# A change to a kernel

A Trainium2 kernel in Tile for eight cores. Each change is traced through the code before it is run; then its result is given, and at the end why.

## The inputs

From the reference program:

~~~python
D_MODEL = 1024
BATCH = 1
SEQ = 1024
DEPTH = 1
D_CONV = D_MODEL // 2
D_POOL = D_MODEL // 2
D_SC = D_MODEL // 2
CONV_A_K = 31
SC_K = 3
POOL_WINDOWS = (2, 4, 8, 16)
N_POOL_GROUPS = len(POOL_WINDOWS)
POOL_GROUP_DIM = D_POOL // N_POOL_GROUPS
POOL_OUT_DIM = D_MODEL // N_POOL_GROUPS
MAX_WINDOW = max(POOL_WINDOWS)
N_BRANCH = 3
PROJ_SPLITS = (D_CONV, 2 * D_CONV, 2 * D_CONV + D_POOL, 2 * D_CONV + D_POOL + D_SC,
               2 * D_CONV + D_POOL + 2 * D_SC, 2 * D_CONV + D_POOL + 3 * D_SC)
D_IN_PROJ = 2 * D_CONV + D_POOL + 3 * D_SC + N_BRANCH * D_MODEL
N_MEM = 256
XATTN_HEADS = 4
XATTN_HEAD_DIM = D_MODEL // XATTN_HEADS
MOE_GROUPS = 4
EXPERTS_PER_GROUP = 4
N_EXPERTS = MOE_GROUPS * EXPERTS_PER_GROUP
EXPERT_TOP_K = 2
D_EXPERT = D_MODEL // 4
EPS = 1e-6
kernel_name = "hybrid_gated_conv_pool_shortconv_hiermoe"
~~~

The reference program's inputs, by name, type and shape, before any split over the cores:

~~~text
x: bfloat16 [1, 1024, 1024]
mem: bfloat16 [1, 256, 1024]
norm_mix_g: bfloat16 [1, 1024]
w_in: bfloat16 [1, 1024, 6144]
conv_a_w: bfloat16 [1, 31, 512]
conv_a_b: bfloat16 [1, 512]
ln_a_g: bfloat16 [1, 512]
ln_a_b: bfloat16 [1, 512]
w_a_out: bfloat16 [1, 512, 1024]
w_pool_grp: bfloat16 [1, 4, 128, 256]
pool_scale: bfloat16 [1, 1024]
conv_c_w: bfloat16 [1, 3, 512]
w_c_out: bfloat16 [1, 512, 1024]
w_o: bfloat16 [1, 1024, 1024]
norm_x_g: bfloat16 [1, 1024]
norm_mem_g: bfloat16 [1, 1024]
w_xq: bfloat16 [1, 1024, 1024]
w_xkv: bfloat16 [1, 1024, 2048]
w_xo: bfloat16 [1, 1024, 1024]
norm_ffn_g: bfloat16 [1, 1024]
w_rg: bfloat16 [1, 1024, 4]
b_rg: bfloat16 [1, 4]
w_re: bfloat16 [1, 1024, 16]
b_re: bfloat16 [1, 16]
w_e_gate: bfloat16 [1, 16, 1024, 256]
w_e_up: bfloat16 [1, 16, 1024, 256]
w_e_down: bfloat16 [1, 16, 256, 1024]
norm_f_g: bfloat16 [1024]
~~~

## The kernel

This version passes the check below.

~~~python
from contextlib import ExitStack
from concourse import mybir, bass
from concourse.replica_groups import get_cc_xor_peer_info
AF = mybir.ActivationFunctionType
OP = mybir.AluOpType
AX = mybir.AxisListType
F32 = mybir.dt.float32
F16 = mybir.dt.float16
BF = mybir.dt.bfloat16
GROUPS = [list(range(8))]
P = 128
HALO = 32
NT = P + HALO
CAP = 48
EPS = 1e-6
QORD = (0, 2, 1, 3)
WARM0 = 9
WARM1 = 6
WARM2 = 8
WARM3 = 4
def input_shard_spec():
    return {}
def kernel(tc, ins, outs):
    nc = tc.nc
    pid = nc.sync.partition_id()
    pid_v = nc.vector.partition_id()
    V, S, G, T = nc.vector, nc.scalar, nc.gpsimd, nc.tensor
    x = ins["x"][0]
    w_in = ins["w_in"][0]
    with ExitStack() as stack:
        per = stack.enter_context(tc.sbuf_pool(name="per", bufs=1))
        wst = stack.enter_context(tc.sbuf_pool(name="wst", bufs=7))
        tmp = stack.enter_context(tc.sbuf_pool(name="tmp", bufs=2))
        pp = stack.enter_context(tc.psum_pool(name="ps", bufs=6))
        pt = stack.enter_context(tc.psum_pool(name="pt", bufs=2))
        ET = mybir.EngineType
        order = ExitStack()
        order.enter_context(tc.manual_schedule(engines={ET.PE, ET.DVE, ET.Activation, ET.Pool}))
        collectives = ExitStack()
        phase = ExitStack()
        cur_pool = [phase.enter_context(tc.sbuf_pool(name="early", bufs=1))]
        def tile(shape, dt, name, tag=None):
            return cur_pool[0].tile(shape, dt, name=name, tag=tag or name)
        def keep(shape, dt, name):
            return per.tile(shape, dt, name=name, tag=name)
        def hl(shape, name):
            return tmp.tile(shape, F16, name=name, tag="hl", bufs=6)
        def big(shape, name, dt=F32):
            return tmp.tile(shape, dt, name=name, tag="b4", bufs=5)
        def psum(shape, dt=F32):
            return pp.tile(shape, dt, name="mm", tag="mm")
        def psum_t(shape, dt=F32):
            return pt.tile(shape, dt, name="tr", tag="tr")
        def stream(shape):
            return wst.tile(shape, BF, name="wchunk", tag="wchunk")
        def load_half(t, w, c0, o0):
            nc.sync.dma_start(out=t[:, :, o0:o0 + 256], in_=w[:, c0:c0 + 256].rearrange("(k p) c -> p k c", p=P))
        def load_chunk(w, c0):
            t = stream([P, 8, 512])
            nc.sync.dma_start(out=t[:], in_=w[:, c0:c0 + 512].rearrange("(k p) c -> p k c", p=P))
            return t
        def bc(ap, n, axis):
            sh = list(ap.shape)
            sh.insert(axis, n)
            return ap.unsqueeze(axis).to_broadcast(sh)
        x_tok = tile([P, 1024], BF, "x_tok")
        nc.sync.dma_start(out=x_tok[:], in_=x[bass.ds(pid * P, P), :])
        x_hal = tile([HALO, 1024], BF, "x_hal")
        nc.sync.dma_start(out=x_hal[:], in_=x[bass.ds(((pid + 7) % 8) * P + (P - HALO), HALO), :])
        vec_at = {}
        def load_vecs(t, names, eng):
            row = 0
            for name, n in names:
                src = ins[name]
                if name == "conv_c_w":
                    src = src[0].rearrange("k (a b) -> (k a) b", b=P)
                else:
                    src = src.rearrange("o (a b) -> (o a) b", b=P)
                eng.dma_start(out=t[row:row + n, :], in_=src)
                vec_at[name] = (t, row)
                row += n
        vec_1 = keep([24, P], BF, "vec_1")
        load_vecs(vec_1, (("norm_mix_g", 8), ("conv_a_b", 4), ("conv_c_w", 12)), nc.scalar)
        vec_b = keep([124, P], BF, "vec_b")
        nc.scalar.dma_start(out=vec_b[:], in_=ins["conv_a_w"][0].rearrange("k (a b) -> (k a) b", b=P))
        wv = stream([P, 8, 512])
        wg = stream([P, 8, 512])
        for o0 in (0, 256):
            load_half(wv, w_in, o0, o0)
            load_half(wg, w_in, 512 + o0, o0)
        wu = load_chunk(w_in, 1024)
        wcx = load_chunk(w_in, 1536)
        wcc_w = load_chunk(w_in, 2560)
        mem_t = tile([P, 2, 1024], BF, "mem_t")
        nc.sync.dma_start(out=mem_t[:], in_=ins["mem"][0].rearrange("(a p) d -> p a d", p=P))
        wkv = tile([P, 8, 2, P], BF, "wkv")
        for j in range(2):
            nc.sync.dma_start(
                out=wkv[:, :, j, :],
                in_=ins["w_xkv"][0][:, bass.ds(pid * P + j * 1024, P)].rearrange("(k p) c -> p k c", p=P))
        wcb = load_chunk(w_in, 2048)
        dum = keep([P, 512], BF, "dum")
        V.memset(dum[:], 0.0)
        act0 = keep([P, 1], F32, "act0")
        S.activation(act0[:], dum[:, 0:1], AF.Tanh)
        def warm(n):
            ps = psum_t([P, 512])
            for _ in range(n):
                T.matmul(ps[:], dum[:, 0:P], dum[:], start=True, stop=True)
        idf = keep([P, P], F32, "idf")
        V.memset(idf[:], 1.0)
        G.affine_select(out=idf[:], in_=idf[:], pattern=[[-1, P]], compare_op=OP.is_equal, fill=0.0, base=0,
                        channel_multiplier=1)
        jp1 = keep([P, 16], F32, "jp1")
        G.iota(jp1[:], pattern=[[1, 16]], base=1, channel_multiplier=0, allow_small_or_imprecise_dtypes=True)
        vec_2 = keep([40, P], BF, "vec_2")
        load_vecs(vec_2, (("norm_mem_g", 8), ("pool_scale", 8), ("ln_a_g", 4), ("ln_a_b", 4), ("norm_x_g", 8),
                          ("norm_ffn_g", 8)), nc.gpsimd)
        kv = tile([P, 8, 1024], F16, "kv")
        ccx = collectives.enter_context(tc.collective(replica_groups=GROUPS, shared_outs=[kv[:]], sems=1))
        rsx = keep([P, 2], F32, "rsx")
        V.memset(rsx[:], 1.0)
        nhalf = keep([P, 2], F32, "nhalf")
        V.memset(nhalf[:], -0.5)
        ones = keep([P, P], F32, "ones")
        V.memset(ones[:], 1.0)
        mtab = keep([P, 8], F32, "mtab")
        V.memset(mtab[:], 1.0)
        V.memset(mtab[:, 0:1], 0.0)
        idb = keep([P, P], BF, "idb")
        V.tensor_copy(idb[:], idf[:])
        idh = keep([P, P], F16, "idh")
        V.tensor_copy(idh[:], idf[:])
        mask = keep([P, 1], F32, "mask")
        warm(WARM0)
        def pow_mhalf(ap):
            G.tensor_tensor(ap, ap, nhalf[:ap.shape[0], 0:ap.shape[1]], OP.pow)
        vcols = {}
        def vec_cols(t, n):
            ps = psum_t([P, n], BF)
            T.transpose(ps[:], t[:], idb[:n, :n])
            v = keep([P, n], F32, f"vcol{n}")
            V.tensor_copy(v[:], ps[:])
            vcols[id(t)] = v
        def cols(name, i, n):
            t, r = vec_at[name]
            return vcols[id(t)][:, r + i:r + i + n]
        vec_cols(vec_1, 24)
        h_hi = tile([P, 8, NT], F16, "h_hi")
        h_lo = tile([P, 8, NT], F16, "h_lo")
        sq = big([P, 1024], "sq")
        S.activation(sq[:], x_tok[:], AF.Square, accum_out=rsx[:, 0:1])
        sqh = big([P, 1024], "sqh")
        V.scalar_tensor_tensor(sqh[:HALO], x_hal[:], 1.0, x_hal[:], OP.mult, OP.mult, accum_out=rsx[:HALO, 1:2])
        V.tensor_scalar(rsx[:], rsx[:], 1.0 / 1024, EPS, OP.mult, OP.add)
        pow_mhalf(rsx[:])
        xT = keep([P, 8, P], BF, "xT")
        xps = []
        for hf in range(2):
            ps = psum([P, 4, NT], BF)
            for k in range(4):
                c = (hf * 4 + k) * P
                T.transpose(ps[:, k, HALO:NT], x_tok[:, c:c + P], idb[:])
                T.transpose(ps[:, k, 0:HALO], x_hal[:, c:c + P], idb[:HALO, :HALO])
            xps.append(ps)
        h1s = []
        def times_g(q):
            h1 = big([P, 2, NT], "h1")
            V.tensor_tensor(h1[:], xps[q // 2][:, (q % 2) * 2:(q % 2) * 2 + 2], bc(cols("norm_mix_g", q * 2, 2), NT, 2),
                            OP.mult)
            h1s.append(h1)
        V.tensor_copy(mask[:], mtab[:, bass.ds(pid_v, 1)])
        times_g(0)
        V.tensor_tensor(rsx[:, 1:2], rsx[:, 1:2], mask[:], OP.mult)
        dgx = keep([P, NT], F32, "dgx")
        V.tensor_scalar(dgx[:, HALO:], idf[:], rsx[:, 0:1], None, OP.mult)
        V.tensor_scalar(dgx[:HALO, 0:HALO], idf[:HALO, :HALO], rsx[:HALO, 1:2], None, OP.mult)
        times_g(1)
        times_g(2)
        psr = psum_t([P, NT])
        T.matmul(psr[:, HALO:], ones[:], dgx[:, HALO:], start=True, stop=True)
        T.matmul(psr[:, 0:HALO], ones[:HALO, :], dgx[:HALO, 0:HALO], start=True, stop=True)
        rb = keep([P, NT], F32, "rb")
        S.copy(rb[:], psr[:])
        for q in range(4):
            sl = slice(q * 2, q * 2 + 2)
            h1 = h1s[q]
            V.tensor_tensor(h1[:], h1[:], bc(rb[:], 2, 1), OP.mult)
            if q == 0:
                times_g(3)
            S.copy(h_hi[:, sl, :], h1[:])
            V.tensor_tensor(h_lo[:, sl, :], h1[:], h_hi[:, sl, :], OP.subtract)
        for hf in range(2):
            S.copy(xT[:, hf * 4:hf * 4 + 4, :], xps[hf][:, :, HALO:])
        def proj(out, w, c0, lo=0):
            for k in range(8):
                T.matmul(out, w[:, k, c0:c0 + P], h_hi[:, k, lo:], start=(k == 0), stop=False)
                T.matmul(out, w[:, k, c0:c0 + P], h_lo[:, k, lo:], start=False, stop=(k == 7))
        def proj_multi(pss, o, w, cs, first, lo):
            for k in range(8):
                for src in (h_hi, h_lo):
                    for ps, c in zip(pss, cs):
                        T.matmul(ps[:, o, lo:], w[:, k, c * P:c * P + P], src[:, k, lo:],
                                 start=(first and k == 0 and src is h_hi), stop=(k == 7 and src is h_lo),
                                 skip_group_check=True)
        wconv = keep([P, 124], F32, "wconv")
        imask = keep([P, 1], F32, "imask")
        V.tensor_scalar(imask[:], mask[:], -1.0, 1.0, OP.mult, OP.add)
        invc = keep([P, 4, 16], F32, "invc")
        for g, w in enumerate((2, 4, 8, 16)):
            V.tensor_scalar(invc[:, g, :], jp1[:], float(w), None, OP.min)
        V.reciprocal(invc[:], invc[:])
        for g, w in enumerate((2, 4, 8, 16)):
            V.tensor_scalar(invc[:, g, :], invc[:, g, :], -1.0 / w, imask[:], OP.add, OP.mult)
        for g, w in enumerate((2, 4, 8, 16)):
            V.tensor_scalar(invc[:, g, :], invc[:, g, :], 1.0 / w, None, OP.add)
        a_sb = tile([P, 4, NT], F32, "a_sb")
        acv = tile([P, 4, P], F32, "acv")
        def tap(c, k):
            w = wconv[:, k * 4 + c:k * 4 + c + 1]
            src = a_sb[:, c, HALO - 30 + k:HALO - 30 + k + P]
            if c < 2:
                if k == 0:
                    V.tensor_scalar(acv[:, c, :], src, w, cols("conv_a_b", c, 1), OP.mult, OP.add)
                else:
                    V.scalar_tensor_tensor(acv[:, c, :], src, w, acv[:, c, :], OP.mult, OP.add)
            elif k == 0:
                S.activation(acv[:, c, :], src, AF.Identity, scale=w, bias=cols("conv_a_b", c, 1))
            else:
                pr = tmp.tile([P, P], F32, name="cpr", tag="cpr", bufs=6)
                S.activation(pr[:], src, AF.Copy, scale=w)
                G.tensor_tensor(acv[:, c, :], acv[:, c, :], pr[:], OP.add)
        taps_v = [(c, k) for k in range(31) for c in (0, 1)]
        taps_p = [(c, k) for k in range(31) for c in (2, 3)]
        def fill(nv, np_):
            for taps, n in ((taps_p, np_), (taps_v, nv)):
                for c, k in taps[:n]:
                    tap(c, k)
                del taps[:n]
        for cp in ((0, 1), (2, 3)):
            pss = [psum([P, 2, NT]) for _ in cp]
            proj_multi(pss, 0, wv, cp, True, 2)
            proj_multi(pss, 1, wg, cp, False, 2)
            if cp[0] == 0:
                ps = psum_t([P, 124], BF)
                T.transpose(ps[:], vec_b[:], idb[:124, :124])
                V.tensor_scalar(wconv[:], ps[:], 0.5, None, OP.mult)
            else:
                fill(16, 0)
            for c, ps in zip(cp, pss):
                tg = tmp.tile([P, NT], F32, name="tg", tag="tg")
                S.activation(tg[:, 2:], ps[:, 1, 2:], AF.Tanh, scale=0.5)
                V.scalar_tensor_tensor(a_sb[:, c, 2:], tg[:, 2:], 1.0, ps[:, 0, 2:], OP.add, OP.mult)
        u = tile([P, 4, NT], F32, "u")
        PL = HALO - 16
        for g in range(0, 4, 2):
            ps = psum([P, 2, NT])
            proj(ps[:, 0, PL:], wu, g * P, PL)
            proj(ps[:, 1, PL:], wu, (g + 1) * P, PL)
            fill(8, 5)
            S.copy(u[:, g:g + 2, PL:], ps[:, :, PL:])
        vec_cols(vec_2, 40)
        rm = keep([P, 2], F32, "rm")
        for a in range(2):
            sqm = big([P, 1024], "sqm")
            S.activation(sqm[:], mem_t[:, a, :], AF.Square, accum_out=rm[:, a:a + 1])
        wcc = keep([P, 12], F32, "wcc")
        V.tensor_scalar(wcc[:], cols("conv_c_w", 0, 12), 2.0, None, OP.mult)
        cc = tile([P, 4, NT], F32, "cc")
        CL = HALO - 2
        lev = []
        for c in range(4):
            ps = psum([P, 2, NT])
            proj(ps[:, 0, CL:], wcx, c * P, CL)
            proj(ps[:, 1, CL:], wcc_w, c * P, CL)
            step = 1 << c
            cur = lev[-1] if lev else u
            nxt = tile([P, 4 - c, NT], F32, f"lev{c}")
            st = PL + 2 * step - 1
            off = 1 if lev else 0
            G.tensor_tensor(nxt[:, :, st:NT], cur[:, off:, st:NT], cur[:, off:, st - step:NT - step], OP.add)
            lev.append(nxt)
            if c == 0:
                V.tensor_scalar(rm[:], rm[:], 1.0 / 1024, EPS, OP.mult, OP.add)
                pow_mhalf(rm[:])
            fill(5, 3)
            if c == 1:
                dgm = keep([P, 2, P], F32, "dgm")
                for a in range(2):
                    V.tensor_scalar(dgm[:, a, :], idf[:], rm[:, a:a + 1], None, OP.mult)
            cx = tmp.tile([P, NT], F32, name="cx", tag="cx")
            S.copy(cx[:, CL:], ps[:, 0, CL:])
            V.tensor_tensor(cc[:, c, CL:], cx[:, CL:], ps[:, 1, CL:], OP.mult)
        m_hi = tile([P, 8, 256], F16, "m_hi")
        m_lo = tile([P, 8, 256], F16, "m_lo")
        psb = psum([P, 4, P])
        m1s = []
        def mem_lo(q4):
            sl = slice(q4 * 2, q4 * 2 + 2)
            V.tensor_tensor(m_lo[:, sl, :], m1s[q4][:], m_hi[:, sl, :], OP.subtract)
        for q4 in range(4):
            ps = psum([P, 2, 256], BF)
            for k in range(2):
                for a in range(2):
                    c = (q4 * 2 + k) * P
                    T.transpose(ps[:, k, a * P:(a + 1) * P], mem_t[:, a, c:c + P], idb[:])
            m1 = big([P, 2, 256], "m1")
            V.tensor_tensor(m1[:], ps[:], bc(cols("norm_mem_g", q4 * 2, 2), 256, 2), OP.mult)
            m1s.append(m1)
            if q4:
                mem_lo(q4 - 1)
            S.copy(m_hi[:, q4 * 2:q4 * 2 + 2, :], m1[:])
            fill(0, 3)
            proj(psb[:, q4, :], wcb, q4 * P, HALO)
        mem_lo(3)
        psr = psum_t([P, 256])
        for a in range(2):
            T.matmul(psr[:, a * P:(a + 1) * P], ones[:], dgm[:, a, :], start=True, stop=True)
        rbm = keep([P, 256], F32, "rbm")
        S.copy(rbm[:], psr[:])
        kv_my = tile([P, 1024], F16, "kv_my")
        ps = psum([P, 256])
        for k in range(8):
            T.matmul(ps[:], wkv[:, k, 0, :], m_hi[:, k, :], start=(k == 0), stop=False)
            T.matmul(ps[:], wkv[:, k, 0, :], m_lo[:, k, :], start=False, stop=(k == 7))
        fill(3, 4)
        kf = tile([P, 256], F32, "kf")
        V.tensor_tensor(kf[:], ps[:], rbm[:], OP.mult)
        S.copy(kv_my[:, 0:256], kf[:])
        V.tensor_tensor(kv_my[:, 256:512], kf[:], kv_my[:, 0:256], OP.subtract)
        ps = psum([P, 2, P])
        for a in range(2):
            for k in range(8):
                T.matmul(ps[:, a, :], m_hi[:, k, a * P:(a + 1) * P], wkv[:, k, 1, :], start=(k == 0), stop=False)
                T.matmul(ps[:, a, :], m_lo[:, k, a * P:(a + 1) * P], wkv[:, k, 1, :], start=False, stop=(k == 7))
        fill(4, 3)
        for a in range(2):
            S.activation(kv_my[:, 512 + a * P:512 + (a + 1) * P], ps[:, a, :], AF.Copy, scale=rm[:, a:a + 1])
            V.scalar_tensor_tensor(kv_my[:, 768 + a * P:768 + (a + 1) * P], ps[:, a, :], rm[:, a:a + 1],
                                   kv_my[:, 512 + a * P:512 + (a + 1) * P], OP.mult, OP.subtract)
        inc = ccx.remote_dma_broadcast_einops(kv[:], kv_my[:], remote_sem=ccx.sems[0], repeat="R p c -> S p R c")
        ccx.wait_inc(ccx.sems[0], inc, acquire=[kv[:]])
        collectives.close()
        gt = tile([P, 24, P], F32, "gt")
        ps2 = keep([P, 8], F32, "ps2")
        V.tensor_scalar(ps2[:], cols("pool_scale", 0, 8), 2.0, None, OP.mult)
        lnh = keep([P, 8], F32, "lnh")
        V.tensor_scalar(lnh[:], cols("ln_a_g", 0, 8), 0.5, None, OP.mult)
        def gate_tile(ps, wch, j):
            proj(ps[:, j, :], wch, j * P, HALO)
        def gate_evac(i, ps):
            sl = slice(i * 4, i * 4 + 4)
            S.activation(gt[:, sl, :], ps[:], AF.Tanh, scale=0.5)
            if i in (2, 3):
                b = bc(ps2[:, i * 4 - 8:i * 4 - 4], P, 2)
                V.scalar_tensor_tensor(gt[:, sl, :], gt[:, sl, :], 1.0, b, OP.add, OP.mult)
        def short_conv():
            ccv = tile([P, 4, P], F32, "ccv")
            for c in range(4):
                for k in range(3):
                    w = wcc[:, k * 4 + c:k * 4 + c + 1]
                    src = cc[:, c, CL + k:CL + k + P]
                    if k == 0:
                        V.tensor_scalar(ccv[:, c, :], src, w, None, OP.mult)
                    else:
                        V.scalar_tensor_tensor(ccv[:, c, :], src, w, ccv[:, c, :], OP.mult, OP.add)
            V.tensor_tensor(ccv[:], ccv[:], psb[:], OP.mult)
            c_hi = tile([P, 4, P], F16, "c_hi")
            c_lo = tile([P, 4, P], F16, "c_lo")
            S.copy(c_hi[:], ccv[:])
            V.tensor_tensor(c_lo[:], ccv[:], c_hi[:], OP.subtract)
            return c_hi, c_lo
        def pool_diff():
            pm = tile([P, 4, P], F32, "pm")
            for g, w in enumerate((2, 4, 8, 16)):
                V.scalar_tensor_tensor(pm[:, g, 16:], lev[g][:, 0, HALO + 16:], 1.0 / w, u[:, g, HALO + 16:],
                                       OP.mult, OP.subtract)
                V.tensor_tensor(pm[:, g, 0:16], lev[g][:, 0, HALO:HALO + 16], invc[:, g, :], OP.mult)
            V.tensor_tensor(pm[:, :, 0:16], pm[:, :, 0:16], u[:, :, HALO:HALO + 16], OP.subtract)
            p_hi = tile([P, 4, P], F16, "p_hi")
            p_lo = tile([P, 4, P], F16, "p_lo")
            S.copy(p_hi[:], pm[:])
            V.tensor_tensor(p_lo[:], pm[:], p_hi[:], OP.subtract)
            return p_hi, p_lo
        for i in (2, 3, 4, 5):
            wch = load_chunk(w_in, 3072 + i * 512)
            ps = psum([P, 4, P])
            for j in range(4):
                gate_tile(ps, wch, j)
            if i == 2:
                fill(5, 6)
            elif i == 3:
                p_hi, p_lo = pool_diff()
                fill(0, 6)
            elif i == 4:
                c_hi, c_lo = short_conv()
                fill(62, 62)
            gate_evac(i, ps)
        wp = keep([P, 4, 256], BF, "wp")
        nc.sync.dma_start(out=wp[:], in_=ins["w_pool_grp"][0].rearrange("g p c -> p g c"))
        wc = stream([P, 4, 1024])
        nc.sync.dma_start(out=wc[:], in_=ins["w_c_out"][0].rearrange("(k p) c -> p k c", p=P))
        wg0 = load_chunk(w_in, 3072)
        wg1 = load_chunk(w_in, 3072 + 512)
        wa = stream([P, 4, 1024])
        nc.sync.dma_start(out=wa[:], in_=ins["w_a_out"][0].rearrange("(k p) c -> p k c", p=P))
        mg = keep([P, 8, P], F32, "mg")
        mt = big([P, 8, P], "mt")
        for hf in range(2):
            ps = psum([P, 4, P])
            for j in range(4):
                d = hf * 4 + j
                g = d // 2
                T.matmul(ps[:, j, :], wp[:, g, (d % 2) * P:(d % 2 + 1) * P], p_hi[:, g, :], start=True, stop=False)
                T.matmul(ps[:, j, :], wp[:, g, (d % 2) * P:(d % 2 + 1) * P], p_lo[:, g, :], start=False, stop=True)
            V.tensor_tensor(mg[:, hf * 4:hf * 4 + 4, :], gt[:, 8 + hf * 4:12 + hf * 4, :], ps[:], OP.mult)
        def mm_tiles(pss, wsel, hi, lo, ks, tiles, first, last):
            for d in tiles:
                for src in (hi, lo):
                    for k in ks:
                        T.matmul(pss[d // 4][:, d % 4, :], wsel(d, k), src[:, k, :],
                                 start=(first and d % 4 == 0 and src is hi and k == ks[0]),
                                 stop=(last and src is lo and k == ks[-1]), skip_group_check=True)
        def branch_mms(wb, hi, lo, evac):
            pss = [psum([P, 4, P]) for _ in range(2)]
            for q in QORD:
                mm_tiles(pss, lambda d, k: wb[:, k, d * P:(d + 1) * P], hi, lo, range(4), (2 * q, 2 * q + 1), True, True)
                evac(q, slice(2 * q, 2 * q + 2), pss[q // 2][:, (q % 2) * 2:(q % 2) * 2 + 2, :])
        def add_branch(g0):
            def evac(q, sl, ps):
                V.scalar_tensor_tensor(mt[:, sl, :], gt[:, g0 + 2 * q:g0 + 2 * q + 2, :], 1.0, ps, OP.add, OP.mult)
                V.tensor_tensor(mg[:, sl, :], mg[:, sl, :], mt[:, sl, :], OP.add)
            return evac
        branch_mms(wc, c_hi, c_lo, add_branch(16))
        asq = big([P, 4, P], "asq")
        S.activation(asq[:], acv[:], AF.Square)
        ps = psum_t([P, 2])
        for c in range(4):
            T.matmul(ps[:, 0:1], acv[:, c, :], ones[:, 0:1], start=(c == 0), stop=(c == 3))
        for c in range(4):
            T.matmul(ps[:, 1:2], asq[:, c, :], ones[:, 0:1], start=(c == 0), stop=(c == 3))
        mv = keep([P, 2], F32, "mv")
        V.tensor_scalar(mv[:], ps[:], 1.0 / 512, None, OP.mult)
        lr = keep([P, 2], F32, "lr")
        V.tensor_tensor(lr[:, 0:1], mv[:, 0:1], mv[:, 0:1], OP.mult)
        V.tensor_tensor(lr[:, 0:1], mv[:, 1:2], lr[:, 0:1], OP.subtract)
        V.tensor_scalar(lr[:, 0:1], lr[:, 0:1], 0.0, EPS, OP.max, OP.add)
        pow_mhalf(lr[:, 0:1])
        V.tensor_tensor(lr[:, 1:2], lr[:, 0:1], mv[:, 0:1], OP.mult)
        dga = keep([P, 2, P], F32, "dga")
        for i in range(2):
            V.tensor_scalar(dga[:, i, :], idf[:], lr[:, i:i + 1], None, OP.mult)
        psg = psum([P, 4, P])
        for j in range(3):
            gate_tile(psg, wg0, j)
        ps = psum_t([P, 2, P])
        for i in range(2):
            T.matmul(ps[:, i, :], ones[:], dga[:, i, :], start=True, stop=True)
        gate_tile(psg, wg0, 3)
        gate_evac(0, psg)
        V.tensor_tensor(acv[:], acv[:], bc(ps[:, 0, :], 4, 1), OP.mult)
        V.tensor_tensor(acv[:], acv[:], bc(ps[:, 1, :], 4, 1), OP.subtract)
        ath = big([P, 4, P], "ath")
        for c in range(4):
            S.activation(ath[:, c, :], acv[:, c, :], AF.Tanh, scale=lnh[:, c:c + 1], bias=lnh[:, 4 + c:5 + c])
            V.tensor_scalar(acv[:, c, :], acv[:, c, :], cols("ln_a_g", c, 1), cols("ln_a_b", c, 1), OP.mult, OP.add)
        V.scalar_tensor_tensor(acv[:], ath[:], 1.0, acv[:], OP.add, OP.mult)
        a_hi = tile([P, 4, P], F16, "a_hi")
        a_lo = tile([P, 4, P], F16, "a_lo")
        S.copy(a_hi[:], acv[:])
        V.tensor_tensor(a_lo[:], acv[:], a_hi[:], OP.subtract)
        psg = psum([P, 4, P])
        for j in range(4):
            gate_tile(psg, wg1, j)
        gate_evac(1, psg)
        order.close()
        order.enter_context(tc.manual_schedule(engines={ET.PE}))
        def load2(w):
            return [load_chunk(w, 0), load_chunk(w, 512)]
        wo = load2(ins["w_o"][0])
        wq = load2(ins["w_xq"][0])
        wxo = load2(ins["w_xo"][0])
        wr = keep([P, 8, 20], BF, "wr")
        nc.sync.dma_start(out=wr[:, :, 0:4], in_=ins["w_rg"][0].rearrange("(k p) c -> p k c", p=P))
        nc.sync.dma_start(out=wr[:, :, 4:20], in_=ins["w_re"][0].rearrange("(k p) c -> p k c", p=P))
        br_t = keep([P, 20], BF, "br_t")
        nc.sync.dma_start(out=br_t[:, 0:4], in_=ins["b_rg"][0:1, :].to_broadcast([P, 4]))
        nc.sync.dma_start(out=br_t[:, 4:20], in_=ins["b_re"][0:1, :].to_broadcast([P, 16]))
        weg = stream([P, 2, 8, 256])
        weu = stream([P, 2, 8, 256])
        wed = stream([P, 2, 2, 1024])
        for j in range(2):
            for t, n in ((weg, "w_e_gate"), (weu, "w_e_up"), (wed, "w_e_down")):
                nc.sync.dma_start(out=t[:, j], in_=ins[n][0][bass.ds(pid + 8 * j, 1)].rearrange("o (k p) c -> p (o k) c", p=P))
        gf = keep([P, 1024], BF, "gf")
        nc.sync.dma_start(out=gf[:], in_=ins["norm_f_g"][:].unsqueeze(0).to_broadcast([P, 1024]))
        mg_hi, mg_lo = hl([P, 8, P], "mg_hi"), hl([P, 8, P], "mg_lo")
        def last_branch(q, sl, ps):
            add_branch(0)(q, sl, ps)
            S.copy(mg_hi[:, sl, :], mg[:, sl, :])
            V.tensor_tensor(mg_lo[:, sl, :], mg[:, sl, :], mg_hi[:, sl, :], OP.subtract)
        branch_mms(wa, a_hi, a_lo, last_branch)
        def mm1024(w2, hi, lo, evac, mid=None, parts=None):
            pss = [psum([P, 4, P]) for _ in range(2)]
            wsel = lambda d, k: w2[d // 4][:, k, (d % 4) * P:(d % 4 + 1) * P]
            mm_tiles(pss, wsel, hi, lo, (0, 1), range(8), True, False)
            if parts:
                parts()
            mm_tiles(pss, wsel, hi, lo, (4, 5), range(8), False, False)
            if mid:
                mid()
            for q in QORD:
                mm_tiles(pss, wsel, hi, lo, (2, 3, 6, 7), (2 * q, 2 * q + 1), False, True)
                evac(q, slice(2 * q, 2 * q + 2), pss[q // 2][:, (q % 2) * 2:(q % 2) * 2 + 2, :])
        def rms_col(sq, name, post):
            ps = psum_t([P, 1])
            for k in range(8):
                T.matmul(ps[:], sq[:, k, :], ones[:, 0:1], start=(k == 0), stop=(k == 7))
            r = keep([P, 1], F32, name)
            V.tensor_scalar(r[:], ps[:], 1.0 / 1024, EPS, OP.mult, OP.add)
            pow_mhalf(r[:])
            post(r)
        x1T = keep([P, 8, P], F32, "x1T")
        hx_hi, hx_lo = hl([P, 8, P], "hx_hi"), hl([P, 8, P], "hx_lo")
        sq1 = big([P, 8, P], "sq1")
        xg1 = big([P, 8, P], "xg1")
        def evac_x1(q, sl, ps):
            V.scalar_tensor_tensor(x1T[:, sl, :], ps, 0.25, xT[:, sl, :], OP.mult, OP.add)
            V.tensor_tensor(xg1[:, sl, :], x1T[:, sl, :], bc(cols("norm_x_g", q * 2, 2), P, 2), OP.mult)
            S.copy(hx_hi[:, sl, :], xg1[:, sl, :])
            V.tensor_tensor(hx_lo[:, sl, :], xg1[:, sl, :], hx_hi[:, sl, :], OP.subtract)
            S.activation(sq1[:, sl, :], x1T[:, sl, :], AF.Square)
        mm1024(wo, mg_hi, mg_lo, evac_x1)
        q_hi = hl([P, 8, P], "q_hi")
        q_lo = hl([P, 8, P], "q_lo")
        r1 = keep([P, 1], F32, "r1s")
        nr1 = keep([P, 1], F32, "nr1")
        def r1_post(r):
            V.tensor_scalar(r1[:], r[:], 1.0 / 16, None, OP.mult)
            V.tensor_scalar(nr1[:], r[:], -1.0 / 16, None, OP.mult)
        def evac_q(q, sl, ps):
            S.copy(q_hi[:, sl, :], ps)
            V.tensor_tensor(q_lo[:, sl, :], ps, q_hi[:, sl, :], OP.subtract)
        mm1024(wq, hx_hi, hx_lo, evac_q, mid=lambda: rms_col(sq1, "r1", r1_post))
        prob = big([P, 4, 256], "prob")
        nmx = keep([P, 4], F32, "nmx")
        den = keep([P, 4], F32, "den")
        pr = hl([P, 4, 256], "pr_hi"), hl([P, 4, 256], "pr_lo")
        pT = hl([P, 8, P], "pT_hi"), hl([P, 8, P], "pT_lo")
        o_hi, o_lo = hl([P, 8, P], "o_hi"), hl([P, 8, P], "o_lo")
        def scores(h):
            hs = slice(h, h + 1)
            ps = psum([P, 256])
            n = 0
            for qt, c0 in ((q_hi, 0), (q_hi, 256), (q_lo, 0)):
                for k in range(2):
                    r = 2 * h + k
                    T.matmul(ps[:], qt[:, r, :], kv[:, r, c0:c0 + 256], start=(n == 0), stop=(n == 5))
                    n += 1
            V.tensor_reduce(nmx[:, hs], ps[:], AX.X, OP.max)
            V.tensor_scalar(nmx[:, hs], nmx[:, hs], nr1[:], None, OP.mult)
            S.activation(prob[:, h, :], ps[:], AF.Exp, bias=nmx[:, hs], scale=r1[:], accum_out=den[:, hs])
            V.reciprocal(den[:, hs], den[:, hs])
            S.activation(pr[0][:, h, :], prob[:, h, :], AF.Copy, scale=den[:, hs])
            V.scalar_tensor_tensor(pr[1][:, h, :], prob[:, h, :], den[:, hs], pr[0][:, h, :], OP.mult, OP.subtract)
        def prob_t(h):
            for t in range(2):
                ph = psum_t([P, 2, P], F16)
                for a in range(2):
                    T.transpose(ph[:, a, :], pr[t][:, h, a * P:(a + 1) * P], idh[:])
                if t == 0:
                    V.tensor_copy(pT[t][:, 2 * h:2 * h + 2, :], ph[:])
                else:
                    S.copy(pT[t][:, 2 * h:2 * h + 2, :], ph[:])
        def pv(h):
            ps = psum([P, 2, P])
            first = True
            for t, c0 in ((0, 512), (0, 768), (1, 512)):
                for j in range(2):
                    for a in range(2):
                        T.matmul(ps[:, j, :], kv[:, 2 * h + j, c0 + a * P:c0 + (a + 1) * P], pT[t][:, 2 * h + a, :],
                                 start=first, stop=(t == 1 and a == 1), skip_group_check=True)
                        first = False
            sl = slice(2 * h, 2 * h + 2)
            S.copy(o_hi[:, sl, :], ps[:])
            V.tensor_tensor(o_lo[:, sl, :], ps[:], o_hi[:, sl, :], OP.subtract)
        for h in QORD:
            scores(h)
        prob_t(0)
        prob_t(2)
        pv(0)
        prob_t(1)
        pv(2)
        prob_t(3)
        pv(1)
        grw = keep([P, 8, 20], F32, "grw")
        V.tensor_tensor(grw[:], wr[:], bc(cols("norm_ffn_g", 0, 8), 20, 2), OP.mult)
        utri = keep([P, P], BF, "utri")
        V.memset(utri[:], 1.0)
        G.affine_select(out=utri[:], in_=utri[:], pattern=[[1, P]], compare_op=OP.is_ge, fill=0.0, base=0,
                        channel_multiplier=-1)
        slot_i = keep([P, CAP], F32, "slot_i")
        G.iota(slot_i[:], pattern=[[1, CAP]], base=1, channel_multiplier=0, allow_small_or_imprecise_dtypes=True)
        x2T = keep([P, 8, P], F32, "x2T")
        xg2 = hl([P, 8, P], "xg2")
        sq2 = big([P, 8, P], "sq2")
        def evac_x2(q, sl, ps):
            V.tensor_tensor(x2T[:, sl, :], ps, x1T[:, sl, :], OP.add)
            S.activation(sq2[:, sl, :], x2T[:, sl, :], AF.Square)
            V.tensor_tensor(xg2[:, sl, :], x2T[:, sl, :], bc(cols("norm_ffn_g", q * 2, 2), P, 2), OP.mult)
        mm1024(wxo, o_hi, o_lo, evac_x2, parts=lambda: pv(3))
        phase.close()
        late = ExitStack()
        cur_pool[0] = late.enter_context(tc.sbuf_pool(name="late", bufs=1, reuse_waits="tile"))
        x2h = tile([P, 8, P], F16, "x2h")
        G.tensor_copy(x2h[:], x2T[:])
        psl = psum([P, 20])
        for k in range(8):
            T.matmul(psl[:], x2T[:, k, :], grw[:, k, :], start=(k == 0), stop=(k == 7))
        r2 = keep([P, 1], F32, "r2s")
        rms_col(sq2, "r2", lambda r: V.tensor_copy(r2[:], r[:]))
        pstt = psum_t([P, 8, P], F16)
        for k in range(8):
            T.transpose(pstt[:, k, :], xg2[:, k, :], idh[:])
        t_tok = tile([P, 8, P], BF, "t_tok")
        S.activation(t_tok[:], pstt[:], AF.Copy, scale=r2[:])
        warm(WARM1)
        lg = tile([P, 20], F32, "lg")
        V.scalar_tensor_tensor(lg[:], psl[:], r2[:], br_t[:], OP.mult, OP.add)
        gmx = tile([P, 1], F32, "gmx")
        V.tensor_reduce(gmx[:], lg[:, 0:4], AX.X, OP.max)
        gpen = tile([P, 4], F32, "gpen")
        V.tensor_scalar(gpen[:], lg[:, 0:4], gmx[:], -1.0e30, OP.is_lt, OP.mult)
        le = tile([P, 16], F32, "le")
        V.tensor_tensor(le[:].rearrange("p (g e) -> p g e", g=4), lg[:, 4:20].rearrange("p (g e) -> p g e", g=4),
                        bc(gpen[:], 4, 2), OP.add)
        top = tile([P, 8], F32, "top")
        V.max(top[:], le[:])
        sel = tile([P, 16], BF, "sel")
        V.tensor_scalar(sel[:], le[:], top[:, 1:2], None, OP.is_ge)
        ps = psum([P, 16])
        T.matmul(ps[:], utri[:], sel[:], start=True, stop=True)
        rk = tile([P, 2, 8], F32, "rk")
        V.tensor_tensor(rk[:].rearrange("p a b -> p (a b)"), ps[:], sel[:], OP.mult)
        perm = tile([P, 2, 8, 64], BF, "perm")
        G.memset(perm[:, :, :, CAP:64], 0.0)
        xsj = [tile([P, 8, 8, CAP], BF, f"xs{j}") for j in range(2)]
        xrj = [tile([P, 8, 8, CAP], BF, f"xr{j}", f"xr_fa{j}") for j in range(2)]
        with tc.collective(replica_groups=GROUPS, shared_outs=[t[:] for t in xrj], sems=2) as ccx:
            incs = []
            for j in range(2):
                V.tensor_tensor(perm[:, j, :, 0:CAP], bc(slot_i[:], 8, 1), bc(rk[:, j, :], CAP, 2), OP.is_equal)
                for k in range(8):
                    ps = psum([P, 8, CAP])
                    T.matmul(ps[:], t_tok[:, k, :], perm[:, j, :, 0:CAP], start=True, stop=True)
                    if k % 2:
                        S.copy(xsj[j][:, :, k, :], ps[:])
                    else:
                        V.tensor_copy(xsj[j][:, :, k, :], ps[:])
                incs.append(ccx.remote_dma_broadcast_einops(
                    xrj[j][:].rearrange("p r k c -> p r (k c)"), xsj[j][:].rearrange("p r k c -> p r (k c)"),
                    remote_sem=ccx.sems[j], rearrange="R p S f -> S p R f"))
            for j in range(2):
                ccx.wait_inc(ccx.sems[j], incs[j], acquire=[xrj[j][:]], expected_ns=4000)
        ngm = tile([P, 2], F32, "ngm")
        V.tensor_scalar(ngm[:, 0:1], gmx[:], -1.0, None, OP.mult)
        V.tensor_scalar(ngm[:, 1:2], top[:, 0:1], -1.0, None, OP.mult)
        gex = tile([P, 4], F32, "gex")
        gsm = tile([P, 1], F32, "gsm")
        S.activation(gex[:], lg[:, 0:4], AF.Exp, bias=ngm[:, 0:1], accum_out=gsm[:])
        e2 = tile([P, 1], F32, "e2")
        S.activation(e2[:], top[:, 1:2], AF.Exp, bias=ngm[:, 1:2])
        ee = tile([P, 16], F32, "ee")
        S.activation(ee[:], le[:], AF.Exp, bias=ngm[:, 1:2])
        V.scalar_tensor_tensor(e2[:], e2[:], 1.0, gsm[:], OP.add, OP.mult)
        V.reciprocal(e2[:], e2[:])
        gate = tile([P, 2, 8], F32, "gate")
        gv = gate[:].rearrange("p a b -> p (a b)")
        V.scalar_tensor_tensor(gv, ee[:], e2[:], sel[:], OP.mult, OP.mult)
        V.tensor_scalar(gv, gv, 0.5, None, OP.mult)
        pg = tile([P, 8, 2, 64], BF, "pg")
        for j in range(2):
            G.tensor_tensor(pg[:, :, j, :], perm[:, j], bc(gate[:, j, :], 64, 2), OP.mult)
        wT = tile([P, 8, P], BF, "wT")
        warm(WARM2)
        ps = psum_t([P, 8, P], BF)
        for r in range(8):
            T.transpose(ps[:, r, :], pg[:, r].rearrange("p j c -> p (j c)"), idb[:])
        V.tensor_copy(wT[:], ps[:])
        aT = tile([P, 2, 2, 8, 64], BF, "aT")
        G.memset(aT[:], 0.0)
        for j in range(2):
            for f in range(2):
                pg_ = psum([P, 8, CAP])
                pu_ = psum([P, 8, CAP])
                for w, o in ((weg, pg_), (weu, pu_)):
                    for k in range(8):
                        T.matmul(o[:], w[:, j, k, f * P:(f + 1) * P], xrj[j][:, :, k, :], start=(k == 0), stop=(k == 7))
                th = tmp.tile([P, 8, CAP], F32, name="th", tag="th")
                S.activation(th[:], pg_[:], AF.Tanh, scale=0.5)
                V.scalar_tensor_tensor(th[:], th[:], 1.0, pg_[:], OP.add, OP.mult)
                V.tensor_tensor(aT[:, j, f, :, 0:CAP], th[:], pu_[:], OP.mult)
        ND = 4
        DW = 1024 // ND
        y2 = [tile([P, 2, 8, DW], BF, f"y{i}", f"y_fa{i}") for i in range(2)]
        yq = [y2[i // 2][:, i % 2] for i in range(ND)]
        yr = [tile([P, 8, DW], BF, f"yr{i}") for i in range(ND)]
        n = 0
        with tc.collective(replica_groups=GROUPS, shared_outs=[t[:] for t in yr], sems=ND) as ccx:
            incs = []
            for i in range(ND):
                for r in range(0, 8, 2):
                    ps = psum([P, 2, DW])
                    for rr in range(2):
                        for f in range(2):
                            for j in range(2):
                                T.matmul(ps[64 * j:64 * j + 64, rr, :], aT[:, j, f, r + rr, :],
                                         wed[:, j, f, i * DW:(i + 1) * DW], start=(f == 0), stop=(f == 1))
                    if n % 2:
                        S.copy(yq[i][:, r:r + 2], ps[:])
                    else:
                        V.tensor_copy(yq[i][:, r:r + 2], ps[:])
                    n += 1
                incs.append(ccx.remote_dma_broadcast_einops(
                    yr[i][:], yq[i], remote_sem=ccx.sems[i], rearrange="R p S d -> S p R d"))
            for i in range(ND):
                ccx.wait_inc(ccx.sems[i], incs[i], acquire=[yr[i][:]], expected_ns=2000)
        pso = []
        ssf = tile([P, ND], F32, "ssf")
        for i in range(ND):
            ps = psum([P, DW])
            for j in range(DW // P):
                T.matmul(ps[:, j * P:(j + 1) * P], x2h[:, i * (DW // P) + j, :], idh[:], start=(j == 0), stop=False,
                         skip_group_check=True)
            pso.append(ps)
            if i == 0:
                warm(WARM3)
        for i in range(ND):
            ps = pso[i]
            for r in range(8):
                T.matmul(ps[:], wT[:, r, :], yr[i][:, r, :], start=False, stop=(r == 7), skip_group_check=True)
            sqf = big([P, DW], "sqf")
            S.activation(sqf[:], ps[:], AF.Square, accum_out=ssf[:, i:i + 1])
        rf = tile([P, 1], F32, "rf")
        V.tensor_reduce(rf[:], ssf[:], AX.X, OP.add)
        V.tensor_scalar(rf[:], rf[:], 1.0 / 1024, EPS, OP.mult, OP.add)
        pow_mhalf(rf[:])
        fin = [tile([P, 512], BF, f"fin{hf}") for hf in range(2)]
        fa = [tile([P, 7, 512], BF, f"fa{hf}", f"xr_fa{hf}") for hf in range(2)]
        for t in fa:
            for r in range(7):
                G.memset(t[:, r, :], 0.0)
        ov = outs[0][0].rearrange("(r p) d -> p r d", p=P)
        with tc.collective(replica_groups=GROUPS, shared_outs=[t[:] for t in fa], sems=2) as ccx:
            for hf in range(2):
                for i in range(2):
                    d0 = i * DW
                    V.scalar_tensor_tensor(fin[hf][:, d0:d0 + DW], pso[hf * 2 + i][:], rf[:],
                                           gf[:, hf * 512 + d0:hf * 512 + d0 + DW], OP.mult, OP.mult)
            for arm in tc.SwitchCoreId([ET.Pool]):
                rank = arm.logical % 8
                if rank:
                    to = get_cc_xor_peer_info(arm.logical, rank, node_id_4=arm.node_id_4)
                    for hf in range(2):
                        ccx.remote_dma(fa[hf][:, rank - 1, :], fin[hf][:], remote_sem=ccx.sems[hf], pid=to.peer_pid,
                                       routing_id=to.peer_routing_id, dma_engine_mask=to.peer_dma_mask)
                else:
                    ccx.wait_entry_barrier(synchronizes=[t[:] for t in fa])
                    inc = sum(get_cc_xor_peer_info(arm.logical + r, r, node_id_4=arm.node_id_4).peer_dma_mask.bit_count()
                              for r in range(1, 8))
                    for hf in range(2):
                        ccx.wait_inc(ccx.sems[hf], inc, acquire=[fa[hf][:]])
        for hf, eng in enumerate((nc.sync, nc.scalar)):
            ds = slice(hf * 512, hf * 512 + 512)
            eng.dma_start(out=ov[:, 0, ds], in_=fin[hf][:])
            eng.dma_start(out=ov[:, 1:8, ds], in_=fa[hf][:])
        late.close()
        order.close()
~~~

## The check

Each version is built for the chip and then run in the instruction-level simulator with its race detector on. The run must end, and the outputs must be finite and agree with the reference within bounds. A version can fail by a data race, a semaphore race, a deadlock, NaN or inf, wrong values, a read of memory that it has not written, or a refusal by the build. The simulator fills memory that was never written with NaN and refuses most reads of bytes that still belong to an earlier tile. Tile gives a tile its slot at its first write; tiles of one tag take their slots in the order in which the code first writes them, while other ready work may be reordered; a deadlock over slots is found when the kernel is built. The race detector takes semaphore waits and drains, with what follows from them, as order. Queue order serves between TensorE's matmuls and transposes, except in the row-tile case below; on another engine it does not order a compute instruction's write after an earlier compute instruction's read, whatever the distance. It also counts as data races, when nothing orders them, two engines on one PSUM bank and 32-partition quadrant, reads included; two matmuls from different row tiles of one tiling mode into one bank and quadrant; and two Pool instructions in which different Q7 cores both read or both write the same 16 partitions, the cores being counted from each operand's start partition. A wait on an engine's compute instruction covers its earlier compute instructions. Most reads of SBUF or PSUM bytes last written under another tensor's name are refused, padding included.

## Change 1, to the kernel above

~~~diff
--- before.py
+++ after.py
@@ -11,7 +11,7 @@
 P = 128
 HALO = 32
 NT = P + HALO
-CAP = 48
+CAP = 40
 EPS = 1e-6
 QORD = (0, 2, 1, 3)
 WARM0 = 9
@@ -612,8 +612,6 @@
         phase.close()
         late = ExitStack()
         cur_pool[0] = late.enter_context(tc.sbuf_pool(name="late", bufs=1, reuse_waits="tile"))
-        x2h = tile([P, 8, P], F16, "x2h")
-        G.tensor_copy(x2h[:], x2T[:])
         psl = psum([P, 20])
         for k in range(8):
             T.matmul(psl[:], x2T[:, k, :], grw[:, k, :], start=(k == 0), stop=(k == 7))
@@ -640,11 +638,13 @@
         V.tensor_scalar(sel[:], le[:], top[:, 1:2], None, OP.is_ge)
         ps = psum([P, 16])
         T.matmul(ps[:], utri[:], sel[:], start=True, stop=True)
+        psn = psum_t([1, 16])
+        T.matmul(psn[:], utri[:, P - 1:P], sel[:], start=True, stop=True)
         rk = tile([P, 2, 8], F32, "rk")
         V.tensor_tensor(rk[:].rearrange("p a b -> p (a b)"), ps[:], sel[:], OP.mult)
         perm = tile([P, 2, 8, 64], BF, "perm")
         G.memset(perm[:, :, :, CAP:64], 0.0)
-        xsj = [tile([P, 8, 8, CAP], BF, f"xs{j}") for j in range(2)]
+        xsj = [tile([P, 8, 8, CAP], BF, f"xs{j}", f"xs_fa{j}") for j in range(2)]
         xrj = [tile([P, 8, 8, CAP], BF, f"xr{j}", f"xr_fa{j}") for j in range(2)]
         with tc.collective(replica_groups=GROUPS, shared_outs=[t[:] for t in xrj], sems=2) as ccx:
             incs = []
@@ -687,6 +687,51 @@
         for r in range(8):
             T.transpose(ps[:, r, :], pg[:, r].rearrange("p j c -> p (j c)"), idb[:])
         V.tensor_copy(wT[:], ps[:])
+        most = tile([1, 2], F32, "most")
+        V.tensor_reduce(most[:, 0:1], psn[:], AX.X, OP.max)
+        over = tile([1, 1], mybir.dt.int32, "over")
+        V.tensor_scalar(over[:], most[:, 0:1], CAP + 0.5, None, OP.is_gt)
+        flag = nc.values_load(over[:], min_val=0, max_val=1)
+        with tc.If(flag > 0):
+            left = tile([P, 16], F32, "left")
+            V.scalar_tensor_tensor(left[:], rk[:].rearrange("p a b -> p (a b)"), CAP + 0.5, gv, OP.is_gt, OP.mult)
+            dgo = tile([P, P], F32, "dgo")
+            V.tensor_scalar(dgo[:], idf[:], r2[:], None, OP.mult)
+            ps = psum_t([P, P])
+            T.matmul(ps[:], ones[:], dgo[:], start=True, stop=True)
+            rb2 = tile([P, P], F32, "rb2")
+            V.tensor_copy(rb2[:], ps[:])
+            ao = tile([P, 2, P], BF, "ao")
+            ho = tile([P, 2, 2, P], F32, "ho")
+            to_ = tile([P, 2, P], F32, "to")
+            gb = tile([P, P], F32, "gb")
+            for e in range(16):
+                wge, wue, wde = stream([P, 8, 256]), stream([P, 8, 256]), stream([P, 2, 1024])
+                for t, n in ((wge, "w_e_gate"), (wue, "w_e_up"), (wde, "w_e_down")):
+                    nc.sync.dma_start(out=t[:], in_=ins[n][0][e].rearrange("(k p) c -> p k c", p=P))
+                V.tensor_scalar(dgo[:], idf[:], left[:, e:e + 1], None, OP.mult)
+                ps = psum_t([P, P])
+                T.matmul(ps[:], ones[:], dgo[:], start=True, stop=True)
+                V.tensor_copy(gb[:], ps[:])
+                for i, w in enumerate((wge, wue)):
+                    ps = psum([P, 2, P])
+                    for f in range(2):
+                        for k in range(8):
+                            T.matmul(ps[:, f, :], w[:, k, f * P:(f + 1) * P], xg2[:, k, :], start=(k == 0), stop=(k == 7))
+                    V.tensor_tensor(ho[:, i], ps[:], bc(rb2[:], 2, 1), OP.mult)
+                S.activation(to_[:], ho[:, 0], AF.Tanh, scale=0.5)
+                V.scalar_tensor_tensor(to_[:], to_[:], 1.0, ho[:, 0], OP.add, OP.mult)
+                V.tensor_tensor(to_[:], to_[:], ho[:, 1], OP.mult)
+                V.tensor_tensor(ao[:], to_[:], bc(gb[:], 2, 1), OP.mult)
+                for hf in range(2):
+                    ps = psum([P, 4, P])
+                    for j in range(4):
+                        for f in range(2):
+                            d = hf * 4 + j
+                            T.matmul(ps[:, j, :], wde[:, f, d * P:(d + 1) * P], ao[:, f, :], start=(f == 0), stop=(f == 1))
+                    V.tensor_tensor(x2T[:, hf * 4:hf * 4 + 4, :], x2T[:, hf * 4:hf * 4 + 4, :], ps[:], OP.add)
+        x2h = tile([P, 8, P], F16, "x2h")
+        G.tensor_copy(x2h[:], x2T[:])
         aT = tile([P, 2, 2, 8, 64], BF, "aT")
         G.memset(aT[:], 0.0)
         for j in range(2):
@@ -746,12 +791,14 @@
         V.tensor_scalar(rf[:], rf[:], 1.0 / 1024, EPS, OP.mult, OP.add)
         pow_mhalf(rf[:])
         fin = [tile([P, 512], BF, f"fin{hf}") for hf in range(2)]
-        fa = [tile([P, 7, 512], BF, f"fa{hf}", f"xr_fa{hf}") for hf in range(2)]
-        for t in fa:
-            for r in range(7):
+        near = [tile([P, 3, 512], BF, f"near{hf}", f"xr_fa{hf}") for hf in range(2)]
+        far = [tile([P, 4, 512], BF, f"far{hf}", f"xs_fa{hf}") for hf in range(2)]
+        for t in near + far:
+            for r in range(t.shape[1]):
                 G.memset(t[:, r, :], 0.0)
+        landing = [t[:] for t in near + far]
         ov = outs[0][0].rearrange("(r p) d -> p r d", p=P)
-        with tc.collective(replica_groups=GROUPS, shared_outs=[t[:] for t in fa], sems=2) as ccx:
+        with tc.collective(replica_groups=GROUPS, shared_outs=landing, sems=4) as ccx:
             for hf in range(2):
                 for i in range(2):
                     d0 = i * DW
@@ -762,17 +809,20 @@
                 if rank:
                     to = get_cc_xor_peer_info(arm.logical, rank, node_id_4=arm.node_id_4)
                     for hf in range(2):
-                        ccx.remote_dma(fa[hf][:, rank - 1, :], fin[hf][:], remote_sem=ccx.sems[hf], pid=to.peer_pid,
+                        dst = near[hf][:, rank - 1, :] if rank < 4 else far[hf][:, rank - 4, :]
+                        ccx.remote_dma(dst, fin[hf][:], remote_sem=ccx.sems[hf + 2 * (rank >= 4)], pid=to.peer_pid,
                                        routing_id=to.peer_routing_id, dma_engine_mask=to.peer_dma_mask)
                 else:
-                    ccx.wait_entry_barrier(synchronizes=[t[:] for t in fa])
-                    inc = sum(get_cc_xor_peer_info(arm.logical + r, r, node_id_4=arm.node_id_4).peer_dma_mask.bit_count()
-                              for r in range(1, 8))
-                    for hf in range(2):
-                        ccx.wait_inc(ccx.sems[hf], inc, acquire=[fa[hf][:]])
+                    ccx.wait_entry_barrier(synchronizes=landing)
+                    for n, ranks in enumerate((range(1, 4), range(4, 8))):
+                        inc = sum(get_cc_xor_peer_info(arm.logical + r, r, node_id_4=arm.node_id_4).peer_dma_mask.bit_count()
+                                  for r in ranks)
+                        for hf in range(2):
+                            ccx.wait_inc(ccx.sems[hf + 2 * n], inc, acquire=[(near, far)[n][hf][:]])
         for hf, eng in enumerate((nc.sync, nc.scalar)):
             ds = slice(hf * 512, hf * 512 + 512)
             eng.dma_start(out=ov[:, 0, ds], in_=fin[hf][:])
-            eng.dma_start(out=ov[:, 1:8, ds], in_=fa[hf][:])
+            eng.dma_start(out=ov[:, 1:4, ds], in_=near[hf][:])
+            eng.dma_start(out=ov[:, 4:8, ds], in_=far[hf][:])
         late.close()
         order.close()
~~~

### Trace

1. The diff, hunk by hunk.
 - `CAP` goes from 48 to 40: `slot_i`, `perm`, `xsj`, `xrj`, `th`, the PSUM tiles `[P, 8, CAP]`.
 - `x2h` leaves the start of the late phase.
 - `psn` `[1, 16]` is added in the `tr` tag (2 slots); `xs{j}` gets tag `xs_fa{j}`.
 - After `wT`: `most`, `over`, a register `flag`, and `tc.If(flag > 0)` with seven late tiles, `wchunk`, `mm` and `tr` tiles, adding into `x2T`; then `x2h`.
 - `fa` `[P, 7, 512]` becomes `near` `[P, 3, 512]` in `xr_fa{hf}` and `far` `[P, 4, 512]` in `xs_fa{hf}`; `sems` 2 to 4.
 - Sends choose `near` or `far`; four waits; three output DMAs per half.

2. CAP 40. `psum([P, 8, CAP])` is 320 fp32, 1280 B, within one 2 KiB bank. `perm` has columns 0 to 39 written by the comparison and 40 to 63 by `G.memset(perm[:, :, :, CAP:64], 0.0)`, so `pg` reads written bytes. `aT` is zeroed whole, then columns 0 to 39 are written. Each source and destination row of the exchange is 8*40 = 320 elements on both sides. Shapes agree.

3. Does dropping ranks 41 to 48 lose tokens? `perm` compares `slot_i` (1 to 40) with `rk`; rank 41 matches nothing, so such a token contributes zero through `wT`. The fallback must supply it. The count is `T.matmul(psn[:], utri[:, P - 1:P], sel[:])`. `utri[p, j]` stays 1 where j - p >= 0, so column 127 is all ones and `psn` holds each expert's token count. Operands are K=128 bf16, output one partition by 16 fp32 in its own bank: legal. A count of 40 gives 40 > 40.5 false; 41 gives true.

4. Does `psn` block its tag? Sequence on `tr`: `rms_col` r2, `pstt`, `warm(WARM1)`, `psn`, `warm(WARM2)`, the `wT` transposes, then the tiles in the If. `psn` holds one slot until `V.tensor_reduce(most[:, 0:1], psn[:], ...)`. The warm tile takes the other and has no reader; the transposes can follow in it. Even if they wanted the slot of `psn`, the reduce needs only `psn`, and DVE left manual order at `order.close()` (only PE was re-entered), so the reduce can run ahead of the `wT` copy. No cycle is visible.

5. The flag. `over` is int32 `[1, 1]`, written by a DVE comparison to 0 or 1; `values_load` declares 0 to 1. The one element read is written. Only column 0 of `most` is used. `nc.values_load` itself is not printed; its read is of a tile, which Tile tracks.

6. Fallback operands, e = 0, 7, 15. `left` is `(rk > 40.5) * gv`; `gv` already includes the 0.5 that tanh-form SiLU needs. `rk` is flat j*8 + r, and core r loads experts `pid + 8 * j`, so column e is expert e. `ins[n][0][e]` gives gate and up as 8 x 128 by 256, down as 2 x 128 by 1024, matching the three stream shapes. `rb2` is the broadcast of `r2` through `ones` and a diagonal; `xg2` is x2 times `norm_ffn_g` before scaling, so `ho` is the properly normalised projection. `gb` broadcasts `left[:, e]` over partitions, indexed by token on the free axis, as `ao` needs. The result in `ps[:, j, :]` has feature d on partitions and tokens free, the layout of `x2T`. Values are right when taken; when not taken nothing changes.

7. Is `xg2` still there? It is the last tile of tag `hl`, so no later tile takes its slot. Mixed bf16 weights with fp16 moving data are 16-bit on both sides.

8. Slots for `wchunk`. Live across the If: `weg`, `weu`, `wed`, three of seven. The six tiles of `wo`, `wq`, `wxo` have finished readers, so four slots remain, and e = 0 takes three; e = 1 takes one and then waits for the gate matmuls of e = 0; e = 15 likewise. Those readers come earlier in code, so no wait points forward. Sizes are 4096 B against the tag's 8192.

9. PSUM accumulation inside the If. For f = 0 the group ends at k = 7 before f = 1 starts with `start`. The Trainium skill says that `first_mm` clears the bits of the whole bank, not data, so a finished group keeps its sum; the same holds for j and f in the down product. Reads of `ps` follow the writes through Tile's bank-level dependency. DVE instructions take at most one PSUM tensor: `ho`, `x2T` adds and copies each have one. Act reads `ho` in SBUF. Pool has no work in the If.

10. Moved `x2h`. `G.tensor_copy(x2h[:], x2T[:])` now follows the If and reads `x2T` after the adds; its only readers are `T.matmul(... x2h[:, ...], idh[:], start=(j == 0) ...)`, far below. `x2T` sits in `per`, so its storage lasts. Pool neighbours: the `pg` multiplies before and `aT` memset after start at partition 0, so each Q7 core serves its own 16 partitions.

11. Space. Late additions are 64 + 512 + 512 + 512 + 2048 + 1024 + 512 plus small ones, about 5.2 KB. `xr_fa` falls from 7168 to 5120 twice and `xs_fa` from 6144 to 5120 twice, 6 KB back; `th` shrinks too. No growth worth summing.

12. Reuse of `xs_fa` for `far`. Could a peer write `far` while core 0 is still sending `xs0`? `far` gets its slot at `G.memset(t[:, r, :], 0.0)`, which must follow the release of `xs`, including the send that reads it. `far` is in `shared_outs`, so the memset is tied to the peers' permission to write. The send's completion tracking is not printed; the release of a tile depends on all its accessors, and a send names `xsj` as its source. Moreover `far` is 4096 B of a 5120 B slot and is memset whole before its output DMA reads it, so no byte under the old name is read.

13. Indices. Rank 1 goes to `near` row 0, rank 3 to row 2, rank 4 to `far` row 0, rank 7 to row 3. Output rows 1:4 come from `near`, 4:8 from `far`: rank r lands in row r. Halves use fin 0 and 1.

14. Semaphores. Rank 2 increments `sems[hf + 0]`, rank 5 `sems[hf + 2]`. The waits sum the masks over 1 to 3 for `sems[0]`, `sems[1]` and over 4 to 7 for `sems[2]`, `sems[3]`. Each wait equals the whole of its increments, so no partial count can satisfy it, as the skill's DMA page warns against. Acquires name `near[hf]` and `far[hf]` correctly.

15. Does the If split cores? Only a core with overflow takes it, and no collective or remote send stands inside, so others merely wait longer. The Python name `n` is reset by `n = 0` before the y loop.

16. Forecast. No step ended in a fault. The riskiest new access is the remote write into `far` over bytes that the `xs` sends read; the memset's slot wait plus `shared_outs=landing` closes it. Remaining doubt is the conditional block's treatment by the builder. A pass is expected.

Verdict before the run: it passes the check (chance of passing: 75 in 100).

### Result

The version deadlocked.

~~~text
concourse.bass_interp.DeadlockException: Deadlock detected!
Tile near0_4039 (needed by I-4043, InstMemset from kernel.py::798) is waiting for a slot of tag 'xr_fa0' of pool 'late' (bufs=1); all of that tag's slots are held by xr0_2460.
Tile near1_4040 (needed by I-4046, InstMemset from kernel.py::798) is waiting for a slot of tag 'xr_fa1' of pool 'late' (bufs=1); all of that tag's slots are held by xr1_2461.
Tile wchunk_2587 (needed by I-2574, BassTileConditionalBlock from kernel.py::695) is waiting for a slot of tag 'wchunk' (without tag= or offset=, a tile's tag is its name) of pool 'wst' (bufs=7); only 3 of that tag's slots are held (by wchunk_1682, wchunk_1683, wchunk_1684), but this control-flow block can't start until as many are free as its body uses.
If the tiles on a line above must be live at the same time, raise bufs= for their tag or give some of them another tag.
Core 0, ins I-3708, InstTensorCopy from kernel.py::734 deadlocked waiting for instruction I-3706, InstTensorTensor from kernel.py::732 to complete in instruction I-3708
Core 0, ins I-3708, InstTensorCopy from kernel.py::734 deadlocked waiting for instruction I-3696, InstTensorTensor from kernel.py::732 to complete in instruction I-3708
Core 0, ins I-3713, InstMatmult from kernel.py::743 deadlocked waiting for instruction I-2574, BassTileConditionalBlock from kernel.py::695 to start in instruction I-3713
Core 0, ins I-3713, InstMatmult from kernel.py::743 deadlocked waiting for instruction I-3698, InstMatmult from kernel.py::731 to start in instruction I-3713
Core 0, ins I-3714, InstMatmult from kernel.py::743 deadlocked waiting for instruction I-3698, InstMatmult from kernel.py::731 to start in instruction I-3714
Core 0, ins I-3714, InstMatmult from kernel.py::743 deadlocked waiting for instruction I-3713, InstMatmult from kernel.py::743 to start in instruction I-3714
[cut]
~~~

## Why change 1 failed

Another version passed the same check. Against the failing version:

~~~diff
--- before.py
+++ after.py
@@ -705,8 +705,8 @@
             ho = tile([P, 2, 2, P], F32, "ho")
             to_ = tile([P, 2, P], F32, "to")
             gb = tile([P, P], F32, "gb")
+            wge, wue, wde = stream([P, 8, 256]), stream([P, 8, 256]), stream([P, 2, 1024])
             for e in range(16):
-                wge, wue, wde = stream([P, 8, 256]), stream([P, 8, 256]), stream([P, 2, 1024])
                 for t, n in ((wge, "w_e_gate"), (wue, "w_e_up"), (wde, "w_e_down")):
                     nc.sync.dma_start(out=t[:], in_=ins[n][0][e].rearrange("(k p) c -> p k c", p=P))
                 V.tensor_scalar(dgo[:], idf[:], left[:, e:e + 1], None, OP.mult)
~~~

The message states the rule: "this control-flow block can't start until as many are free as its body uses". Tile schedules everything inside an `If` as one unit, so its slots must be free at once when it starts.

Inside `for e in range(16):` the line `wge, wue, wde = stream([P, 8, 256]), stream([P, 8, 256]), stream([P, 2, 1024])` makes three new `wchunk` tiles per trip, 3 × 16 = 48 in all. The tag has `bufs=7`. `weg`, `weu` and `wed` hold three, as the message says, and are read by the expert matmuls after the block, which leaves 4. How the builder counts reuse inside the body is not printed; the wait with 4 free shows that its need exceeds 4. The need cannot be the bare count of the body's tiles, because the version that passed still makes 17 `tr` tiles (`bufs=2`) and 64 `mm` tiles (`bufs=6`) in the body; no tile of those two tags is live across the block.

The block `I-2574` therefore never starts. The TensorE stream is in manual order, so `I-3713`, an expert matmul after the block, waits for the block, and the later matmuls queue behind `I-3713`. Those matmuls read `xrj`, so `xr0_2460` and `xr1_2461` keep their slots and the `near` memsets wait: consequences, not the cause.

The repair moves the `stream` line above the loop. The body then uses three `wchunk` tiles, 3 ≤ 4, and each trip rewrites them under Tile's tracked dependencies. This cures the fault.

On a chip. The build stops while the instructions are being ordered, so no program exists and nothing reaches a chip.

The trace in hindsight. Step 8 went wrong. It reached the right numbers, three slots live and four free, then reasoned that "e = 1 takes one and then waits for the gate matmuls of e = 0", as if the body were straight-line code whose tiles get slots one by one. That was assumed, not checked: the tiles are created under `with tc.If(flag > 0):`, and Tile treats such a block as a discrete unit. Sixteen trips of three `stream` calls give 48 tiles against 4 free slots, all countable from the printed code; the message confirms that the demand is taken at the block's start. Step 16 left only vague doubt about the block's treatment by the builder.

Step 15 asks only what the cores do at run time, which presupposes that the block can be placed: with TensorE in manual order, a block that cannot be placed stops every later matmul, whether or not the branch would be taken. Step 14 treats the waits as partial-count questions; `wait_inc` by default only declares a count, but the totals there are right. Step 12 concerns `xs_fa`, on which the printed message names no wait; the handover that could not occur is that of `xr_fa0` and `xr_fa1` to `near`, since the expert matmuls that read `xrj` never got scheduled.

To carry over. When a tag has tiles that are live across a Tile `If`, compare the body's tiles of that tag, all loop trips included, with the slots that those live tiles leave free; do not count on reuse between trips to bring the body's need under that number.
